# A change to a kernel

A Trainium2 kernel in Tile. Each change is traced through the code before it is run; then its result is given, and at the end why.

## The inputs

From the reference program:

~~~python
D_MODEL = 2048
BATCH = 1
SEQ = 256
DEPTH = 1
DEC_BATCH = 8
DEC_SEQ = 4
PAST_LEN = 2048
PAGE_SIZE = 128
HEAD_DIM = 128
HEADS_PER_GROUP = 4
GROUPS = ((128, 1), (512, 4), (2048, 16))
N_GROUPS = 3
N_ATT_HEADS = N_GROUPS * HEADS_PER_GROUP
ATT_WIDTH = N_ATT_HEADS * HEAD_DIM
ATT_OUT = HEADS_PER_GROUP * HEAD_DIM
BAND = 128
ATT_SCALE = HEAD_DIM ** -0.5
Q_BLOCK = 128
D_CONV = D_MODEL
CONV_W = 3
D_FF = 5632
LN_EPS = 1e-5
ALPHA = (2.0 * DEPTH) ** 0.25
BETA = (8.0 * DEPTH) ** -0.25
kernel_name = 'hybrid_shortconv_dilated_swa_convffn_step'
_drawn_inputs = setup_inputs
def setup_inputs(seed: int = 0) -> dict:
    key = jax.random.key(seed)
    ks = jax.random.split(key, 24)
    f32 = jnp.float32
    def nrm(k, shape, scale):
        return jax.random.normal(k, shape, f32) * scale
    col_scale = jnp.concatenate([jnp.full((sz,), sc, f32) for sz, sc in
                                 zip(_proj_sizes(), (BETA, 1.0, 1.0, 1.0, 1.0, BETA, 1.0, 1.0))])
    w_in = nrm(ks[0], (D_MODEL, sum(_proj_sizes())), D_MODEL ** -0.5) * col_scale
    kv_shape = lambda win: (DEC_BATCH, min(win, PAST_LEN), 2, HEADS_PER_GROUP, HEAD_DIM)
    return {
        'x_prompt': nrm(ks[1], (BATCH, SEQ, D_MODEL), 1.0),
        'x_sample': nrm(ks[2], (DEC_BATCH, DEC_SEQ, D_MODEL), 1.0),
        'state_conv_mix': nrm(ks[3], (DEC_BATCH, CONV_W - 1, D_CONV), 1.0),
        'cache_kv0': nrm(ks[4], kv_shape(GROUPS[0][0]), 1.0),
        'cache_kv1': nrm(ks[5], kv_shape(GROUPS[1][0]), 1.0),
        'cache_kv2': nrm(ks[6], kv_shape(GROUPS[2][0]), 1.0),
        'state_conv_ffn': nrm(ks[7], (DEC_BATCH, CONV_W - 1, D_FF), 1.0),
        'w_in': w_in,
        'w_conv_mix': nrm(ks[8], (CONV_W, D_CONV), CONV_W ** -0.5),
        'w_branch_a': nrm(ks[9], (D_CONV, D_MODEL), BETA * D_CONV ** -0.5),
        'w_branch_b': nrm(ks[10], (ATT_OUT, D_MODEL), BETA * ATT_OUT ** -0.5),
        'w_out': nrm(ks[11], (D_MODEL, D_MODEL), BETA * D_MODEL ** -0.5),
        'ln1_g': 1.0 + nrm(ks[12], (D_MODEL,), 0.02),
        'ln1_b': nrm(ks[13], (D_MODEL,), 0.02),
        'w_up': nrm(ks[14], (D_MODEL, 2 * D_FF), BETA * D_MODEL ** -0.5),
        'w_conv_ffn': nrm(ks[15], (CONV_W, D_FF), CONV_W ** -0.5),
        'w_down': nrm(ks[16], (D_FF, D_MODEL), BETA * D_FF ** -0.5),
        'ln2_g': 1.0 + nrm(ks[17], (D_MODEL,), 0.02),
        'ln2_b': nrm(ks[18], (D_MODEL,), 0.02),
    }
def setup_inputs(seed=0):
    import zlib
    import numpy as np
    out = dict(_drawn_inputs(seed))
    spreads = {}
    factors = {'ln1_g': 7.991, 'ln1_b': 7.592, 'ln2_g': 8.015, 'ln2_b': 8.047}
    for name, (base, spread) in spreads.items():
        noise = np.random.default_rng([zlib.crc32(name.encode()), seed]).standard_normal(out[name].shape)
        drawn = base * np.exp(spread * noise) if base else spread * noise
        out[name] = __import__('jax').numpy.asarray(drawn.astype(out[name].dtype))
    for name, factor in factors.items():
        out[name] = (out[name] * factor).astype(out[name].dtype)
    return out
~~~

## The kernel

This version passes the check below. Parts that the changes do not touch are left out, as marked.

~~~python
import math
from contextlib import ExitStack
import numpy as np
import concourse.bass as bass
import concourse.tile as tile
from concourse import mybir
from concourse._compat import with_exitstack
F32 = mybir.dt.float32
F32R = mybir.dt.float32r
AF = mybir.ActivationFunctionType
ALU = mybir.AluOpType
AX = mybir.AxisListType
PSUM = bass.MemoryType.PSUM
P = 128
D = 2048
KD = D // P
SEQ = 256
NB, NT = 8, 4
NS = NB * NT
T = SEQ + NS
H = T // 2
HG = H + 1
HX = 2 * HG + 2
FF = 5632
KF = FF // P
HK = KD // 2
THIRDS = (16, 16, 12)
NG, NH = 3, 4
DIL = (1, 4, 16)
BAND = 128
SCALE = P**-0.5
EPS = 1e-5
ALPHA = 2.0**0.25
UW = SEQ + 2 + NB * (NT + 2)
YW = UW - 2
BIG = 1e30
SW = NG * P + NG * NS
NC = 4
NI = SEQ // NC
NW = P // NC
NQ = P // 32
MB = 1 + 2 + 2
SLOPE = [[float(np.float32(2.0 ** (-8.0 * (g * NH + j + 1) / (NG * NH)))) for j in range(NH)] for g in range(NG)]
C_ID = 0
C_SB = C_ID + P
C_BM = C_SB + SW
C_TM = C_BM + NB * NS
C_M0 = C_TM + NT
C_M1 = C_M0 + NG * P
C_W = C_M1 + NG * 2 * P
R_WCM = 0
R_WCF = R_WCM + KD * 3
R_LN = R_WCF + KF * 3
R_SM = R_LN + 4 * KD
R_SF = R_SM + KD * 2 * NB
R_W = R_SF + KF * 2 * NB
NB_QKV = 3 * NG * NH
N_CT = 18
N_REST = 48
N_PIECE = 2
N_WARM = 16
PACE = 12, 13
LATER = 3
N_MOVES = 7
N_MOVES_TWO = 9
N_LATE = 3
SUM_R = 0, 1, 2, 3
SUM_ALL = 15, 4, 5, 6, 7, 12, 13, 14
AHEAD = 5
PLAIN = range(8, 12)
OUT_ORDER = (0, 1), (1, 1), (2, 1), (3, 1), (15, 1), (8, 2), (4, 2), (6, 2), (10, 2), (12, 2), (14, 1)
N_FILL = 3, 8
MEAN_HI, MEAN_LO, DEV_HI, DEV_LO = range(0, P, 32)
@with_exitstack
def layer_kernel(ctx: ExitStack, tc: tile.TileContext, ins, outs):
    nc = tc.nc
    pe, dve, act, pool, sp = nc.tensor, nc.vector, nc.scalar, nc.gpsimd, nc.sync
    big = ctx.enter_context(tc.tile_pool(name="big", bufs=1))
    wp = ctx.enter_context(tc.tile_pool(name="wp", bufs=3))
    wk = ctx.enter_context(tc.tile_pool(name="wk", bufs=2))
    ps = ctx.enter_context(tc.tile_pool(name="ps", bufs=5, space=PSUM))
    uid = [0]
    def nm(s):
        uid[0] += 1
        return f"{s}_{uid[0]}"
    def sb(pl, shape, tag, dt=F32, bufs=None):
        return pl.tile(shape, dt, tag=tag, name=nm(tag), bufs=bufs)
    def acc(half=H):
        return sb(ps, [P, half, 2], "acc")
    def h2(ap):
        return ap.rearrange("p (h a) -> p h a", h=2)
    def h3(ap):
        return ap.rearrange("p k (h a) -> p k h a", h=2)
    def t2(ap):
        return ap.rearrange("p (a h) -> p h a", h=2)
    def att(cols=512):
        return sb(ps, [P, cols], "att", bufs=2)
    def f32(ap):
        return ap.bitcast(F32)
    loads = [0]
    w_load = [None]
    steps_on = [False]
    no_sync = mybir.DependencyInfo(mybir.DependencyClass.NoSync, mybir.DependencyReason.DATA)
    def behind(i, after):
        tc.add_manual_dep(i.ins, after.ins.name, no_sync, reason="pace")
    copies = [(outs["o_rest"][n], ins["rest"][n]) for n in range(N_REST)]
    copies += [(outs["o_" + c][n], ins[c][n]) for n in range(N_CT) for c in ("ck", "cv")]
    def copy_rest(after):
        if copies:
            behind(sp.dma_start(*copies.pop()), after)
    w_split = []
    def half_block(st, k0, n):
        hi = sb(wp, [P, HK, P], "whi", F32R, bufs=4)
        lo = sb(wp, [P, HK, P], "wlo", F32R, bufs=4)
        w_split[:] = split(hi[:, :n, :], lo[:, :n, :], st[:, k0 : k0 + n, :])
        return hi, lo, n
    def weight_list():
# ... lines 118 to 134 left out
    def prepare():
        src, nk = next(w_left, (None, 0))
        if nk == 0:
            return
        st = sb(wp, [P, KD, P], "wst")
        src = src.rearrange("p (k c) -> p k c", c=P)
        loads[0] += 1
        for k0 in range(0, nk, HK if loads[0] == 1 else nk):
            k = slice(k0, k0 + (HK if loads[0] == 1 else nk))
            d = sp.dma_start(st[:, k, :], src[:, k])
        n = loads[0]
        w_load[0] = d
        if n >= 20 and n % 10 in (0, 3, 7):
            copy_rest(d)
        w_ready.append([half_block(st, k0, min(HK, nk - k0)) for k0 in range(0, nk, HK)])
    last_mm = [None]
    prompt = [None, 0]
    soon, some_time = [], []
    all_heads = [False]
    n_moves = [N_MOVES]
    def some_moves(n):
        for _ in range(n):
            for todo in (soon, some_time):
                if todo:
                    todo.pop(0)()
                    break
    def prompt_step():
        some_moves(N_LATE if all_heads[0] else n_moves[0])
        if prompt[0]:
            prompt[1] -= 1
            if prompt[1] <= 0:
                prompt[1] = next(prompt[0], None)
                if prompt[1] is None:
                    prompt[0] = None
    def product(x):
        w = w_ready.pop(0)
        if not w_ready:
            prepare()
        if steps_on[0]:
            next(steps, None)
        o = acc(x[0].shape[-1])
        mms(o, w, x)
        prompt_step()
        return o.rearrange("p a h -> p h a")
    def mms(out, w, x):
        nk = sum(n for _, _, n in w)
        k = 0
        for hi, lo, n in w:
            for c in range(n):
                xh_k, xl_k = (t[:, k].rearrange("p h a -> p a h") for t in x)
                pe.matmul(out, hi[:, c, :], xh_k, start=k == 0, stop=False)
                pe.matmul(out, hi[:, c, :], xl_k, start=False, stop=False)
                last_mm[0] = pe.matmul(out, lo[:, c, :], xh_k, start=False, stop=k == nk - 1)
                k += 1
    def split(hi, lo, src):
        return act.copy(hi, src), dve.tensor_tensor(lo, src, f32(hi), ALU.subtract)
    ones_d = sb(big, [P, P], "ones_d", F32R)
    ones_p = sb(big, [P, P], "ones_p", F32R)
    pool.memset(f32(ones_d), 1.0 / D)
    pool.memset(f32(ones_p), 1.0 / P)
    zero = nc.const_aps.tensor(0.0, [P, 1], F32)
    zeros = [zero.bitcast(F32R).broadcast_to([P, n]) for n in (P, T)]
    o = sb(ps, [P, T], "acc")
    for _ in range(N_WARM):
        pe.matmul(o, *zeros, start=True, stop=True)
    xh = sb(big, [P, KD, HX], "xh", F32R)[:, :, : 2 * HG].rearrange("p k (h a) -> p k h a", h=2)
    xl = sb(big, [P, KD, HX], "xl", F32R)[:, :, : 2 * HG].rearrange("p k (h a) -> p k h a", h=2)
    x_in = ins["x"].rearrange("p (k t) -> p k t", t=T)
    xs = sb(big, [P, KD, T], "yah")
    w_ready = []
    w_two = sb(big, [P, 2, KD, P], "dd")
    w_two_hi = sb(big, [P, 2, KD, P], "yal", F32R)
    w_two_lo = [sb(wk, [P, 2, HK, P], "cache", F32R, bufs=3) for _ in range(2)]
    w_in_two = ins["w_in"][0:2].rearrange("b p (k c) -> p b k c", c=P)
# ... lines 209 to 211 left out
    for k0 in range(0, KD, N_PIECE):
        k = slice(k0, k0 + N_PIECE)
        if k0 == N_PIECE:
            i_table = act.copy(sb(wk, [P, 2], "wgb", bufs=2), zero.broadcast_to([P, 2]))
        i_x = (sp if k0 else act).dma_start(xs[:, k], x_in[:, k])
        for b in ((0, 2),) if k0 else ((0, 1), (1, 2)):
            b = slice(*b)
            sp.dma_start(w_two[:, b, k], w_in_two[:, b, k])
        sp.dma_start(w_one[:, k], w_in_one[:, k])
    casts, rests = [], []
    for k0 in range(0, KD, N_PIECE):
        k = slice(k0, k0 + N_PIECE)
        h = slice(k0 % HK, k0 % HK + N_PIECE)
        parts = (
            (xh[:, k, :, :H], xl[:, k, :, :H], xs[:, k].rearrange("p k (a h) -> p k h a", h=2)),
# ... lines 227 to 229 left out
        if k0:
            casts += [act.copy(hi, src) for hi, lo, src in parts]
            rests += [dve.tensor_tensor(lo, src, f32(hi), ALU.subtract) for hi, lo, src in parts]
            continue
        by_k, by_block = ([tuple(t[:, e : e + 1] for t in parts[n]) for e in range(2)] for n in range(2))
        casts += [act.copy(hi, src) for hi, lo, src in by_k + [parts[2]]]
        rests += [dve.tensor_copy(hi, src) for hi, lo, src in by_block]
        rests += [
            dve.tensor_tensor(lo, src, f32(hi), ALU.subtract) for hi, lo, src in by_k + by_block + [parts[2]]
        ]
    for row in (casts, rests):
        for before, i in zip(row, row[1:]):
            behind(i, before)
    x = (xh[:, :, :, :H], xl[:, :, :, :H])
    x_gb = (xh[:, :, :, :HG], xl[:, :, :, :HG])
    def first_three():
        prepare()
        o = [acc() for _ in range(3)]
        def first_w(lo, b, k):
            if b < 2:
                return w_two_lo[k // HK][:, b, k % HK] if lo else w_two_hi[:, b, k]
            return (w_one_lo if lo else w_one_hi)[k // HK][:, k % HK]
        before = None
        for k0 in range(0, KD, N_PIECE):
            for term in range(3):
                for blocks in ((0, 1), (2,)) if k0 else ((0,), (1,), (2,)):
                    for k in range(k0, k0 + N_PIECE):
                        xk = x[term == 1][:, k].rearrange("p h a -> p a h")
                        for b in blocks:
                            i = pe.matmul(
                                o[b], first_w(term == 2, b, k), xk,
                                start=k == 0 and term == 0, stop=k == KD - 1 and term == 2,
                            )
                            if before is not None:
                                behind(i, before)
                            before = i
        return [t.rearrange("p a h -> p h a") for t in o]
    cst = sb(big, [P, C_BM], "cst")
    sel = sb(big, [P, 32], "sel")
    pa = sb(big, [P, KD * T], "yal")
    pa_at = [0]
    def pa_take(n):
        pa_at[0] += n
        return pa[:, pa_at[0] - n : pa_at[0]]
# ... lines 274 to 286 left out
    def in_q(at, n):
        return xs_flat[:, at : at + n * P].rearrange("p (b k) -> p b k", k=P)
    n = NG * SEQ
    p_two = sT, in_q(0, MB)
    homes_two = (o_two, m_all[0], oT), (in_q(n, 2), in_q(n + SEQ, 2), xs_flat[:, n + 2 * SEQ : n + 3 * SEQ])
    prm = sb(big, [P, R_W], "prm")
    ident = cst[:, C_ID : C_ID + P]
    ybh = sb(big, [P, NH, T], "ybh", F32R)
    ybl = sb(big, [P, NH, T], "ybl", F32R)
    qk_s = sb(big, [P, KF, 2 + 2 * NB], "qk_s").rearrange("p k r -> p (k r)")
    q_s, k_s = (
        qk_s[:, c * NG * NH * NS : (c + 1) * NG * NH * NS].rearrange("p (g j r) -> p g j r", g=NG, j=NH)
        for c in range(2)
    )
    v_s = sb(big, [P, NH, NG, NS], "v_s")
    def load_distances():
        for h, c0 in ((0, C_M0), (1, C_M1)):
            nk = (1 + h) * P
            m = ins["cst"][:, c0 : c0 + NG * nk].rearrange("(i c) (g k) -> c i g k", c=NC, g=NG)
            for c in range(NC):
                at = slice(c * NW, (c + 1) * NW)
                behind(sp.dma_start(m_near[h][at], m[c, :, 0]), w_load[0])
                behind(sp.dma_start(m_all[h][at], m[c, :, 1:]), w_load[0])
        for h in range(2):
            for c in range(NC):
                at = slice(c * NW, (c + 1) * NW)
                pool.tensor_copy(
                    m_far[at, h, :, : (1 + h) * NW], m_all[h][at].rearrange("p g (i c) -> p c g i", c=NC)[:, c]
                )
    def in_a_row(row):
        for before, i in zip(row, row[1:]):
            behind(i, before)
    def turned(out, src, n_in=P, n_out=P):
        for b in range(0, n_in, 32):
            for a in range(0, n_out, 32):
                behind(dve.transpose(out[b : b + 32, :, a : a + 32], src[a : a + 32, :, b : b + 32]), w_split[1])
            yield
    def to_features(j, o_two, o_squares, oT):
        squares(o_squares, o_two)
        for c in range(NC):
            to = oT.rearrange("p (a h i c) -> p a c h i", a=2, h=2, c=NC // 2)[:, c % 2, c // 2]
            for d in range(0, P, 32):
                move(some_time, (c * 32, d), to[d : d + 32], o_squares[c * 32 : (c + 1) * 32, :, d : d + 32], True)
        some_time.append(lambda: split(h2(ybh[:, j])[:, :, :P], h2(ybl[:, j])[:, :, :P], h2(oT)))
    o_next = []
    def far_keys(h, g):
        at = (1 + h) * P + (g - 1) * NI
        return slice(at, at + (1 + h) * NW)
    def output_row():
        row = []
        for j, v, p, sums, homes in o_next:
            po = sb(ps, [P, SEQ], "acc")
# ... lines 339 to 350 left out
        return row
    def squares(out, src):
        behind(dve.transpose(out, src), w_split[1])
    def move(todo, quadrants, out, src, on_dve=False):
        if len(set(quadrants)) == 1:
            pool.tensor_copy(out, src)
        elif on_dve:
            todo.append(lambda: behind(dve.tensor_copy(out, src), w_split[1]))
        else:
            todo.append(lambda: behind(act.copy(out, src), w_split[0]))
    def moved(out, src, on_dve=False):
        for a in range(0, P, 32):
            for b in range(0, P, 32):
                move(soon, (a, b), out[b : b + 32, :, a : a + 32], src[a : a + 32, :, b : b + 32], on_dve)
# ... lines 365 to 367 left out
        row = [last_mm[0]]
        for n, (j, kT, k_class) in enumerate(heads):
            s3[n] += [near_two[:, n * 2 * P : (n + 1) * 2 * P], sb(ps, [P, 3 * P], *(("att", F32, 2), ("long", F32, 1))[n])]
# ... lines 371 to 388 left out
    def no_keys():
        pool.memset(s_half[0][:, P:].rearrange("p (g k) -> p g k", g=NG - 1)[:, :, NW:], -BIG)
# ... lines 391 to 401 left out
        sums = []
# ... lines 403 to 410 left out
    def values(vT):
        squares(v_squares[:, :2], vT[:, 0, :SEQ].rearrange("p (b k) -> p b k", b=2))
        for g in range(1, NG):
            squares(
                v_squares[:, 2:, (g - 1) * NI : g * NI].rearrange("p c (h i) -> p c h i", i=32),
                vT[:, g, :SEQ].rearrange("p (h i c) -> p c h i", h=2, c=NC),
            )
    def first_head(vT):
        values(vT)
        moved(v_two[0], v_squares)
        yield 1
# ... lines 422 to 424 left out
        sums = [softmax(0, s3[0])]
# ... lines 426 to 443 left out
        sums = softmax(j, s3[0])
# ... lines 445 to 464 left out
    def far_tile(tile, w, sums, b):
        n = NH // 2
        rows = slice(b * NT, (b + 1) * NT)
        for h in range(2):
            j = slice(h * n, (h + 1) * n)
            t = tile[:, h * n_half : (h + 1) * n_half]
            yield t, t, w[:, j, rows], sums[:, j, :, rows].rearrange("p j q t -> p j t q")
    def near_tile(tile, w, sums, t, b0):
        n = NB // 4
        for h in range(2):
            b = slice(b0 + h * n, b0 + (h + 1) * n)
            yield (
                halves[h], tile[:, h * n_half : (h + 1) * n_half],
                w.rearrange("p j (b t) -> p t b j", t=NT)[:, t, b],
                sums.rearrange("p j q (b t) -> p t b j q", t=NT)[:, t, b],
            )
    def weighted(part, on_act):
        out, t, w, _ = part
        n = w.shape[1], w.shape[2], P
        o, t = (a.rearrange("p (a b c) -> p a b c", a=n[0], b=n[1]) for a in (out, t))
        if on_act:
            for a in range(n[0]):
                for b in range(n[1]):
                    behind(act.activation(o[:, a, b], t[:, a, b], AF.Copy, scale=w[:, a, b : b + 1]), w_split[0])
            return
        behind(pool.tensor_tensor(o, t, w.unsqueeze(3).broadcast_to([P, *n]), ALU.mult), w_split[1])
    def folded(part):
        t, _, _, out = part
        behind(dve.tensor_reduce(
            out, t.rearrange("p (a b q c) -> p a b q c", a=out.shape[1], b=out.shape[2], c=32), AX.X, ALU.add,
            apply_transpose=True,
        ), w_split[1])
    def sample_steps():
# ... lines 498 to 503 left out
        sums_k, sums_v = (
            [sw[i][:, at * n : (at + 1) * n].rearrange("p (j q r) -> p j q r", j=NH, q=NQ) for i, at in where]
            for where in (((1, 0), (0, 0), (0, 1)), ((0, 1), (1, 0), (1, 1)))
        )
        by_key = sw[1][:, n : n + NG * P]
        def by_row(t):
            return t.rearrange("p (j r) -> p j r", j=NH)
        def four_parts(out, sums, **flags):
            return [
                pe.matmul(by_row(out[q * 32 : (q + 1) * 32]), sel, sums[:, :, q], **flags) for q in range(NQ)
            ]
        ps_s = []
        def key_sums():
            pk = att(NG * P)
            row = []
            for g in range(NG):
                row += four_parts(pk[:, g * P : (g + 1) * P], sums_k[g], start=True, stop=True)
            some_moves(len(soon + some_time))
            all_heads[0] = True
            row = output_row() + row
            ps_s.append(att(NG * NS))
            row += [
                pe.matmul(
                    ps_s[0][j * NS : (j + 1) * NS, k * NS : (k + 1) * NS], q_s[:, k, j, :],
                    k_s[:, k, j, :], start=True, stop=True,
                )
                for k in range(NG) for j in range(NH)
            ]
            in_a_row([last_mm[0]] + row)
            act.copy(by_key, pk)
        def by_fours(blocks):
            todo = blocks()
            return lambda: next(todo, None)
        def scores_by_row():
            yield from turned(*(t[:, : NG * P].rearrange("p (g k) -> p g k", g=NG) for t in (s, by_key)))
        def scores():
            dve.tensor_tensor(s[:, : NG * P], s[:, : NG * P], sbias[:, : NG * P], ALU.add)
            dve.tensor_tensor(s[:, NG * P :], ps_s[0], sbias[:, NG * P :], ALU.add)
            st = sb(wk, [P, 4], "st", bufs=4)
            dve.reduce_max(st[:, 0:1], s, AX.X)
            dve.tensor_scalar_mul(st[:, 1:2], st[:, 0:1], -SCALE)
            act.activation(s, s, AF.Exp, bias=st[:, 1:2], scale=SCALE, accum_out=st[:, 2:3])
            dve.reciprocal(st[:, 3:4], st[:, 2:3])
            dve.tensor_scalar_mul(s, s, st[:, 3:4])
        def weights_by_key():
            blocks = sw[1][:, : (NG + 1) * P].rearrange("p (g k) -> p g k", k=P)
            for b in range(0, P, 32):
                n = NG + (b < NG * NS)
                yield from turned(s_key[b : b + 32, :n], blocks[:, :n, b : b + 32], 32)
        def new_values():
            yield from turned(vn, v_s.rearrange("p j g r -> p j (g r)"), NG * NS)
        def prompt_features():
            some_moves(len(some_time))
        def output():
            po = att(P)
            row = [last_mm[0]]
            for g in range(NG):
                row += four_parts(po, sums_v[g], start=g == 0, stop=g == NG - 1)
                if g == 0:
                    for j in range(NH):
                        at = slice(j * NS, (j + 1) * NS)
                        row += [
                            pe.matmul(
                                po[b : b + 32, at], vn[:, j, b : b + 32], sTn[:, at], start=False, stop=False,
                            )
                            for b in range(0, P, 32)
                        ]
            in_a_row(row)
            split(*(h3(t)[:, :, :, P:] for t in (ybh, ybl)), po.rearrange("p (j a h) -> p j h a", j=NH, h=2))
        for i, o in enumerate(range(0, P, 32)):
            if i == 1:
                dve.tensor_tensor(sel, ident[:, :32], ident[:, 32:64], ALU.add)
            elif i:
                dve.tensor_tensor(sel, sel, ident[:, o : o + 32], ALU.add)
        todo = {}
        def at(n, what, *args):
            todo.setdefault(n, []).append((what, args))
        tiles = {}
        def load(which, n):
            tiles[which, n] = t = sb(wk, [P, 2048], "cache", bufs=3)
            behind(sp.dma_start(t, ins[which][n]), w_load[0])
        parts = {}
        def multiply(u, h, which, n, t):
            w, sums = (q_s, sums_k) if which == "ck" else (sT.rearrange("p g (j r) -> p g j r", j=NH), sums_v)
            if h:
                pass
            elif n < 2:
                parts[u] = list(near_tile(tiles[which, n], w[:, 0], sums[0], t, n * NB // 2))
            else:
                g, b = 1 + (n - 2) // NB, (n - 2) % NB
                parts[u] = list(far_tile(tiles[which, n], w[:, g], sums[g], b))
            weighted(parts[u][h], h == 1)
        def fold(u, h):
            folded(parts[u][h])
# ... lines 598 to 601 left out
        for which, order in (("ck", far + near), ("cv", near + far)):
            for i, (n, t) in enumerate(order):
                for h in range(2):
                    when = now + (2 * i + h) * PACE[0] // PACE[1]
# ... lines 606 to 620 left out
        at(when + 3, output)
        first = {load: 0, fold: 1, scores: 3}
        for n in range(when + 4):
            for what, args in sorted(todo.get(n, ()), key=lambda a: first.get(a[0], 2)):
                what(*args)
            yield
    steps = sample_steps()
    q_first = first_three()
    for j in range(NH):
        for g in range(NG):
            q = (q_first.pop(0) if q_first else product(x)).rearrange("p h a -> p (a h)")
            act.copy(
                q_all[:, j, g].rearrange("p (h c i) -> p h c i", h=2, c=NC),
                q[:, :SEQ].rearrange("p (h i c) -> p h c i", h=2, c=NC),
            )
            act.copy(q_s[:, g, j], q[:, SEQ:])
            if j == 1 and g == 1:
                load_distances()
            elif j == 1:
                for dst, src in ((prm, ins["prm"]),) if g else ((cst, ins["cst"][:, :C_BM]),):
                    behind(sp.dma_start(dst, src), w_load[0])
            steps_on[0] = j * NG + g >= NH * NG - 1 - LATER
    for j in range(NH):
        kT, vT = (kv[:, j % 2, c] for c in range(2))
        k_class = []
        for g in range(NG):
            for t in (kT, vT):
                o = product(x).rearrange("p h a -> p a h")
                act.copy(t[:, g, :].rearrange("p (a h) -> p a h", h=2), o)
                if g and t is kT:
                    k = sb(wk, [P, YW], "cy", bufs=2) if j else sb(wk, [P, UW + 2], "u", bufs=2)
                    k_class.append(k[:, :SEQ].rearrange("p (c i) -> p c i", c=NC))
                    act.copy(k_class[-1], o.rearrange("p a h -> p (a h)")[:, :SEQ].rearrange("p (i c) -> p c i", c=NC))
        pool.tensor_copy(k_s[:, :, j, :], kT[:, :, SEQ:])
        pool.tensor_copy(v_s[:, j], vT[:, :, SEQ:])
# ... lines 656 to 664 left out
    def conv_in(u, state):
        pool.memset(u[:, 0:2], 0.0)
        tail = u[:, SEQ + 2 :].rearrange("p (b r) -> p b r", b=NB)
        pool.tensor_copy(tail[:, :, 0:2], prm[:, state : state + 2 * NB].rearrange("p (b r) -> p b r", b=NB))
        return u[:, 2 : SEQ + 2], tail[:, :, 2:]
    def conv(u, w0):
        y = sb(wk, [P, YW], "cy", bufs=2)
        act.activation(y, u[:, :YW], AF.Copy, scale=prm[:, w0 : w0 + 1])
        for i in (1, 2):
            dve.scalar_tensor_tensor(y, u[:, i : i + YW], prm[:, w0 + i : w0 + i + 1], y, ALU.mult, ALU.add)
        return y
    def of_tokens(p, s):
        return t2(p), s.rearrange("p b (r h) -> p h b r", h=2)
    def of_halves(t):
        return t[:, :, :P], t[:, :, P:].rearrange("p h (b r) -> p h b r", b=NB)
    def last_rows(dst, u):
        pool.tensor_copy(dst[:, 0:2], u[:, SEQ : SEQ + 2])
        return pool.tensor_copy(
            dst[:, 2:].rearrange("p (b r) -> p b r", b=NB),
            u[:, SEQ + 2 :].rearrange("p (b r) -> p b r", b=NB)[:, :, NT:],
        )
    def gated(out, y, o, add=None):
        yt = y[:, SEQ : SEQ + NB * (NT + 2)].rearrange("p (b r) -> p b r", b=NB)
        for a, b, c in zip(of_halves(h2(out)), of_tokens(y[:, :SEQ], yt[:, :, 2:]), of_halves(o)):
            if add is None:
                dve.tensor_tensor(a, b, c, ALU.mult)
            elif len(a.shape) == 3:
                dve.scalar_tensor_tensor(a, c, add, b, ALU.add, ALU.mult)
            else:
                for h in range(2):
                    dve.scalar_tensor_tensor(a[:, h], c[:, h], add, b[:, h], ALU.add, ALU.mult)
    cm = sb(big, [P, KD, 2 + 2 * NB], "cm")
    for i in range(KD):
        ph = product(x)
        h = sb(wk, [P, T], "h", bufs=2)
        act.copy(h2(h), ph)
        pc = product(x)
        u = sb(wk, [P, UW + 2], "u", bufs=2)
        up, us = conv_in(u[:, :UW], R_SM + i * 2 * NB)
        for a, b, c in zip(of_tokens(up, us), of_halves(h2(h)), of_halves(pc)):
            dve.tensor_tensor(a, b, c, ALU.mult)
        last_rows(cm[:, i], u[:, :UW])
        y = conv(u, R_WCM + i * 3)
        pb = product(x)
        if i == 0:
            yah, yal = (sb(big, [P, KD, T], n, F32R) for n in ("yah", "yal"))
        ya = sb(wk, [P, T], "ya", bufs=2)
        gated(ya, y, pb)
# ... lines 713 to 715 left out
    for i in range(KD):
        pg = product(x)
        sg = sb(wk, [P, T], "h", bufs=2)
        act.activation(h2(sg), pg, AF.Sigmoid)
        o = product((h3(yah), h3(yal)))
        dve.tensor_tensor(h2(ma[:, i]), h2(sg), o, ALU.mult)
    for _ in steps:
        pass
    steps_on[0] = False
    mxh = sb(big, [P, KD, T], "yah", F32R)
    mxl = sb(big, [P, KD, T], "yal", F32R)
    for i in range(KD):
        pg = product(x)
        sg = sb(wk, [P, T], "h", bufs=2)
        act.activation(h2(sg), pg, AF.Sigmoid)
        o = product((h3(ybh), h3(ybl)))
        m = sb(wk, [P, T], "ya", bufs=2)
        dve.tensor_tensor(h2(m), h2(sg), o, ALU.mult)
        pool.tensor_tensor(m, m, ma[:, i], ALU.add)
        split(mxh[:, i], mxl[:, i], m)
    dd = sb(big, [P, KD, T], "dd")
    lw = sb(wk, [P, 7, T], "cache", bufs=3)
    class Norm:
        def __init__(self, g, b, tail):
            self.g, self.b, self.tail = g, b, tail
            self.s1, self.s2, self.c = (lw[:, k] for k in range(3))
        def first(self, d):
            hi = sb(wk, [P, T], "ya", F32R, bufs=2)
            act.copy(hi, d)
            p = att(T)
            pe.matmul(p, ones_p, hi, start=True, stop=True)
            act.copy(h2(self.c) if self.tail else self.c, t2(p) if self.tail else p)
            dve.tensor_tensor(d, d, p, ALU.subtract)
        def add(self, i, d):
            last = i == KD - 1
            q = self.s2 if i == 0 else sb(wk, [P, T], "cy", bufs=2)
            act.activation(q, d, AF.Square)
            i_sum = None
            if i == 0:
                i_sum = pool.tensor_copy(self.s1, d)
            elif not last or not self.tail:
                pool.tensor_tensor(self.s1, self.s1, d, ALU.add)
                i_sum = pool.tensor_tensor(self.s2, self.s2, q, ALU.add)
            if i == KD - 2:
                act.activation(lw[:, 3, 0:1], q[:, 0:1], AF.Abs_reciprocal_sqrt)
            if i == KD - 1 - self.tail:
                self.w = w = sb(big, [P, 4, T], "ybl", F32R)
                split(w[:, 0:2], w[:, 2:4], lw[:, 0:2])
            if last:
                p = self.p1, self.p2 = att(T), att(T)
                row = [last_mm[0]]
                for k in range(4):
                    row.append(
                        pe.matmul(p[k % 2], ones_d, self.w[:, k], start=k < 2, stop=k >= 2 and not self.tail)
                    )
                if self.tail:
                    row += [pe.matmul(o, f32(ones_d), e, start=False, stop=True) for o, e in zip(p, (d, q))]
                in_a_row(row)
                last_mm[0] = row[-1]
            return i_sum
        def at(self, c, i):
            return prm[:, c + i : c + i + 1]
        def finish(self):
            mu, v, r, t = (lw[:, k] for k in range(3, 7))
            act.copy(mu, self.p1)
            act.activation(t, self.p1, AF.Square)
            dve.scalar_tensor_tensor(v, self.p2, EPS, t, ALU.add, ALU.subtract)
            act.activation(r, v, AF.Abs_reciprocal_sqrt)
            dve.tensor_tensor(t, r, r, ALU.mult)
            dve.scalar_tensor_tensor(t, t, -0.5, v, ALU.mult, ALU.mult)
            dve.scalar_tensor_tensor(r, t, 1.5, r, ALU.add, ALU.mult)
            dve.scalar_tensor_tensor(mu, mu, -1.0, r, ALU.mult, ALU.mult)
            self.r, self.nmr = r, mu
        def factors(self, w):
            g, b = (prm[:, c : c + KD] for c in (self.g, self.b))
            n = KD // 4
            for i in range(0, KD, n):
                k = slice(i, i + n)
                f = sb(wk, [P, n, P], "sw", F32R, bufs=1)
                pool.memset(f32(f), 0.0)
                act.activation(f[:, :, MEAN_HI], g[:, k], AF.Copy, scale=-1.0)
                act.activation(f[:, :, MEAN_LO], g[:, k], AF.Copy, scale=-1.0)
                dve.scalar_tensor_tensor(
                    f[:, :, MEAN_HI + 1], g[:, k], -1.0, f32(f[:, :, MEAN_HI]), ALU.mult, ALU.subtract
                )
                act.copy(f[:, :, DEV_HI], b[:, k])
                act.copy(f[:, :, DEV_LO], b[:, k])
                dve.tensor_tensor(f[:, :, DEV_HI + 1], b[:, k], f32(f[:, :, DEV_HI]), ALU.subtract)
                yield
                p = att(n * P).rearrange("p (k c) -> p k c", k=n)
                for _ in turned(p, f32(f)):
                    pass
                yield
                act.copy(w[:, k], p)
        def prepare(self, i, d, hi, lo):
            return act.activation(hi, d, AF.Copy, scale=self.at(self.g, i)), dve.scalar_tensor_tensor(
                lo, d, self.at(self.g, i), f32(hi), ALU.mult, ALU.subtract
            )
        def finish_out(self, dh, dl, d_plain, w, rows, d_last, g_last, y, out):
            mu, t, r = (lw[:, k] for k in range(2, 5))
            mean, v = self.p1, self.p2
            r0 = sb(ps, [P, T], "acc")
            in_act = [act.activation(t, mean, AF.Square), act.copy(mu, mean)]
            def lower(at, src):
                return dve.tensor_tensor(rows[at : at + 32], src[at : at + 32], f32(rows[at : at + 32]), ALU.subtract)
            in_act.append(act.copy(rows[: MEAN_LO + 32], mean[: MEAN_LO + 32]))
            in_dve = [dve.scalar_tensor_tensor(v, v, EPS, t, ALU.add, ALU.subtract)]
            in_dve.append(lower(MEAN_LO, mean))
            in_act.append(act.activation(r0, v, AF.Abs_reciprocal_sqrt))
            in_act.append(act.activation(t, r0, AF.Square))
            in_dve.append(dve.scalar_tensor_tensor(t, t, -0.5, v, ALU.mult, ALU.mult))
            in_dve.append(dve.scalar_tensor_tensor(r, t, 1.5, r0, ALU.add, ALU.mult))
            in_pe = [last_mm[0]]
            idle = sb(ps, [P, T], "long", bufs=1)
            def fill(n):
                in_pe.extend(pe.matmul(idle, ident_r, dh[:, 0], start=True, stop=True) for _ in range(n))
            def parts(i):
                o = sb(ps, [P, T], "acc")
                if i == KD - 1:
                    in_pe.append(pe.matmul(o, g_last, d_last, start=True, stop=False))
                else:
                    in_pe.append(pe.matmul(o, ident_r, dh[:, i], start=True, stop=False))
                    in_pe.append(pe.matmul(o, ident_r, dl[:, i], start=False, stop=False))
                return o
            def product_r(i, o):
                in_dve.append(dve.tensor_tensor(y[:, i], o, r, ALU.mult))
            early = [(i, parts(i)) for i in SUM_R]
            fill(N_FILL[0])
            in_pe += [pe.matmul(o, w[:, i], rows, start=False, stop=True) for i, o in early]
            fill(N_FILL[1])
            dev = mean
            for n, (i, o) in enumerate(early):
                if n == 2:
                    in_dve.append(dve.tensor_tensor(dev, v, r, ALU.mult))
                    i_dev = act.copy(rows[DEV_HI:], dev[DEV_HI:])
                product_r(i, o)
            in_dve.append(lower(DEV_LO, dev))
            def complete(i, o):
                in_pe.append(pe.matmul(o, w[:, i], rows, start=False, stop=True))
                product_r(i, o)
            late = [(i, parts(i)) for i in SUM_ALL[:AHEAD]]
            for o in late[: AHEAD - 1]:
                complete(*o)
            for n, i in enumerate(SUM_ALL[AHEAD:], AHEAD - 1):
                late.append((i, parts(i)))
                complete(*late[n])
            complete(*late[-1])
            in_pool = []
            for b, op in ((mu, ALU.subtract), (r, ALU.mult)):
                for k0 in range(0, len(PLAIN), 2):
                    k = d_plain[:, k0 : k0 + 2]
                    in_pool.append(pool.tensor_tensor(k, k, b.unsqueeze(1).broadcast_to([P, 2, T]), op))
            for k0, n in OUT_ORDER:
                for i in range(k0, k0 + n):
                    if i in SUM_R:
                        in_act.append(act.activation(y[:, i], y[:, i], AF.Identity, bias=self.at(self.b, i)))
                        if i == SUM_R[1]:
                            in_act.append(i_dev)
                    elif i in PLAIN:
                        in_act.append(act.activation(
                            y[:, i], d_plain[:, i - PLAIN[0]], AF.Identity, bias=self.at(self.b, i),
                            scale=self.at(self.g, i),
                        ))
                sp.dma_start(out[:, k0 : k0 + n, :], y[:, k0 : k0 + n, :])
            for row in (in_act, in_dve, in_pool, in_pe):
                in_a_row(row)
    n1 = Norm(R_LN, R_LN + KD, False)
    for i in range(KD):
        o = product((h3(mxh), h3(mxl)))
        xf = sb(wk, [P, T], "h", bufs=2)
        pool.tensor_tensor(h2(xf), f32(x[0][:, i]), f32(x[1][:, i]), ALU.add)
        if i == 0:
            dve.scalar_tensor_tensor(h2(dd[:, i]), h2(xf), ALPHA, o, ALU.mult, ALU.add)
            n1.first(dd[:, i])
            for c in range(2):
                split(xh[:, :, c, H], xl[:, :, c, H], prm[:, R_LN + c * KD : R_LN + (c + 1) * KD])
        else:
            dve.scalar_tensor_tensor(xf, xf, ALPHA, n1.c, ALU.mult, ALU.subtract)
            dve.tensor_tensor(h2(dd[:, i]), h2(xf), o, ALU.add)
        act.activation(x[0][:, i], h2(dd[:, i]), AF.Copy, scale=n1.at(n1.g, i))
        dve.scalar_tensor_tensor(
            x[1][:, i], h2(dd[:, i]), n1.at(n1.g, i), f32(x[0][:, i]), ALU.mult, ALU.subtract
        )
        n1.add(i, dd[:, i])
    n1.finish()
    def normed(o):
        w = sb(wk, [P, 2], "wgb", bufs=2)
        act.copy(w, o[:, :, H])
        t = sb(wk, [P, T], "h", bufs=2)
        dve.tensor_tensor(h2(t), o[:, :, :H], h2(n1.r), ALU.mult)
        dve.scalar_tensor_tensor(t, n1.nmr, w[:, 0:1], t, ALU.mult, ALU.add)
        return h2(t), w[:, 1:2]
    cf = sb(big, [P, KF, 2 + 2 * NB], "qk_s")
    f = 0
    n2 = Norm(R_LN + 2 * KD, R_LN + 3 * KD, True)
    n2_w = sb(wk, [P, KD, P], "cache", F32R, bufs=3)
    factors = n2.factors(n2_w)
    ident_r = sb(big, [P, P], "v_s", F32R)
    act.copy(ident_r, ident)
    sums = []
    for part, nf in enumerate(THIRDS):
        gh = sb(big, [P, KD, T], "yah", F32R)
        gl = sb(big, [P, KD, T], "yal", F32R)
        for k in range(nf):
            pa = product(x_gb if part == 0 else x)
            u = sb(wk, [P, UW + 2], "u", bufs=2)
            up, us = conv_in(u[:, :UW], R_SF + f * 2 * NB)
            if part == 0:
                pa, b1 = normed(pa)
                for a, b in zip(of_tokens(up, us), of_halves(pa)):
                    act.activation(a, b, AF.Identity, bias=b1)
            else:
                for a, b in zip(of_tokens(up, us), of_halves(pa)):
                    act.copy(a, b)
            i_rows = last_rows(cf[:, f], u[:, :UW])
            y = conv(u, R_WCF + f * 3)
# ... lines 932 to 942 left out
            if part == 0:
                with tc.issue_after(i_rows.ins):
                    pool.tensor_tensor(dd[:, k], dd[:, k], n1.r, ALU.mult)
                    pool.tensor_tensor(dd[:, k], dd[:, k], n1.nmr, ALU.add)
                act.activation(dd[:, k], dd[:, k], AF.Identity, bias=n1.at(n1.b, k), scale=n1.at(n1.g, k))
        if f == KF:
            sp.dma_start(outs["o_cf"].rearrange("p (k r) -> p k r", k=KF), cf)
        if f == KF:
            dh, dl = (sb(big, [P, KD, T], n, F32R) for n in ("xh", "xl"))
            n2_rows = sb(big, [P, T], "ybh", F32R)
            pool.memset(f32(n2_rows[DEV_HI:]), 0.0)
            g_last = sb(wk, [P, P], "ya", bufs=2)
            act.activation(g_last, ident, AF.Copy, scale=n2.at(n2.g, KD - 1))
            d_plain = sb(wk, [P, len(PLAIN), T], "sw", bufs=1)
        for i in range(KD):
            o = product((h3(gh), h3(gl)))
            if part == 0:
                for i_x, *before in zip(split(x[0][:, i], x[1][:, i], h2(dd[:, i])), last_split, w_split):
                    for b in before:
                        behind(i_x, b)
                dve.scalar_tensor_tensor(h2(dd[:, i]), h2(dd[:, i]), ALPHA, o, ALU.mult, ALU.add)
            elif f < KF:
                dve.tensor_tensor(h2(dd[:, i]), h2(dd[:, i]), o, ALU.add)
            else:
                if i > 0:
                    i_c = pool.tensor_tensor(dd[:, i], dd[:, i], n2.c, ALU.subtract)
                    if i > 2:
                        behind(i_c, sums[i - 3])
                by_sum = i not in PLAIN
                d = sb(wk, [P, T], "h", bufs=2) if by_sum else d_plain[:, i - PLAIN[0]]
                dve.tensor_tensor(
                    d.rearrange("p (a h) -> p a h", h=2), dd[:, i].rearrange("p (h a) -> p a h", h=2),
                    o.rearrange("p h a -> p a h"), ALU.add,
                )
                if i == 0:
                    n2.first(d)
                sums.append(n2.add(i, d))
                if by_sum and i < KD - 1:
                    n2.prepare(i, d, dh[:, i], dl[:, i])
    yf = sb(big, [P, KD, T], "yah")
    y_out = outs["o_y"].rearrange("p (k t) -> p k t", k=KD)
    n2.finish_out(dh, dl, d_plain, n2_w, n2_rows, d, g_last, yf, y_out)
def _constants():
# ... lines 986 to 993 left out
    slopes = np.array(SLOPE, np.float64)
    row = np.arange(P)
    rj, rb, rt = row // NS, row % NS // NT, row % NT
    for g in range(NG):
        i = np.arange(P)
# ... lines 999 to 1001 left out
        else:
            dist = np.broadcast_to(DIL[g] * (P - i)[None, :], (P, P))
            ok = np.ones((P, P), bool)
        v = -slopes[g][rj][:, None] * dist / SCALE
# ... lines 1006 to 1015 left out
def _blocks(w, order=None):
    k, n = w.shape
    b = w.reshape(k // P, P, n // P, P).transpose(2, 1, 0, 3)
    if order is not None:
        b = b[order]
    return np.ascontiguousarray(b).reshape(-1, P, k)
def _by_feature(a, k):
    a = a.reshape(-1, k, P)
    return a.transpose(2, 1, 0).reshape(P, -1)
def _shapes():
    return {
        "o_y": (P, KD * T),
        "o_k": (NH, P, NG * T),
        "o_v": (NH, P, NG * T),
        "o_cm": (P, KD * (2 + 2 * NB)),
        "o_cf": (P, KF * (2 + 2 * NB)),
        "o_ck": (N_CT, P, 2048),
        "o_cv": (N_CT, P, 2048),
        "o_rest": (N_REST, P, 2048),
    }
# ... lines 1036 to 1088 left out
def _collect(r):
    y = r["o_y"].reshape(P, KD, T).transpose(2, 1, 0).reshape(T, D)
    def rows(o, k):
        o = o.reshape(P, k, 2 + 2 * NB).transpose(2, 1, 0).reshape(2 + 2 * NB, k * P)
        return o[:2].reshape(1, 2, k * P), o[2:].reshape(NB, 2, k * P)
    cm_p, cm_s = rows(r["o_cm"], KD)
    cf_p, cf_s = rows(r["o_cf"], KF)
    kv = np.stack([r[n].reshape(NH, P, NG, T).transpose(2, 3, 0, 1) for n in ("o_k", "o_v")], axis=2)
    new = kv[:, SEQ:].reshape(NG, NB, NT, 2, NH, P)
# ... lines 1098 to 1105 left out
    def old(n):
        k = ck[n : n + NB].reshape(NB, P, NH, 4, P).transpose(0, 4, 3, 2, 1)
        v = cv[n : n + NB].reshape(NB, P, NH, 4, P).transpose(0, 1, 3, 2, 4)
        return np.stack([k, v], axis=3)
# ... lines 1110 to 1112 left out
    )
    kv_s = [np.concatenate([o[:, NT:], new[g]], axis=1) for g, o in enumerate((old0, old1, old2))]
    return (
        y[:SEQ].reshape(1, SEQ, D),
# ... lines 1117 to 1128 left out
def kernel(**inputs):
# ... lines 1130 to 1133 left out
    for name, a in _lay_out(inputs).items():
        a = np.ascontiguousarray(a)
        arrays[f"in_{name}"] = a
        ins[name] = nc.dram_tensor(f"in_{name}", a.shape, F32, kind="ExternalInput").ap()
    for name, shape in _shapes().items():
        outs[name] = nc.dram_tensor(f"out_{name}", shape, F32, kind="ExternalOutput").ap()
# ... lines 1140 to 1145 left out
~~~

## The check

Each version is built for the chip and then run in the instruction-level simulator with its race detector on. The run must end, and the outputs must be finite and agree with the reference within bounds. A version can fail by a data race, a semaphore race, a deadlock, NaN or inf, wrong values, a read of memory that it has not written, or a refusal by the build. The simulator fills memory that was never written with NaN and refuses most reads of bytes that still belong to an earlier tile. Tile gives a tile its slot at its first write; tiles of one tag take their slots in the order in which the code first writes them, while other ready work may be reordered; a deadlock over slots is found when the kernel is built. The race detector takes semaphore waits and drains, with what follows from them, as order. Queue order serves between TensorE's matmuls and transposes, except in the row-tile case below; on another engine it does not order a compute instruction's write after an earlier compute instruction's read, whatever the distance. It also counts as data races, when nothing orders them, two engines on one PSUM bank and 32-partition quadrant, reads included; two matmuls from different row tiles of one tiling mode into one bank and quadrant; and two Pool instructions in which different Q7 cores both read or both write the same 16 partitions, the cores being counted from each operand's start partition. A wait on an engine's compute instruction covers its earlier compute instructions. Most reads of SBUF or PSUM bytes last written under another tensor's name are refused, padding included.

## Change 1, to the kernel above

~~~diff
--- before.py
+++ after.py
@@ -66,10 +66,11 @@
 N_LATE = 3
 SUM_R = 0, 1, 2, 3
 SUM_ALL = 15, 4, 5, 6, 7, 12, 13, 14
-AHEAD = 5
+AHEAD = 3
 PLAIN = range(8, 12)
-OUT_ORDER = (0, 1), (1, 1), (2, 1), (3, 1), (15, 1), (8, 2), (4, 2), (6, 2), (10, 2), (12, 2), (14, 1)
-N_FILL = 3, 8
+OUT_ORDER = (0, 1), (1, 1), (2, 1), (3, 1), (15, 1), (4, 2), (6, 2), (12, 2), (8, 2), (14, 1), (10, 2)
+N_FILL = 6
+TQ = T // NQ
 MEAN_HI, MEAN_LO, DEV_HI, DEV_LO = range(0, P, 32)
 @with_exitstack
 def layer_kernel(ctx: ExitStack, tc: tile.TileContext, ins, outs):
@@ -758,18 +759,31 @@
                 i_sum = pool.tensor_tensor(self.s2, self.s2, q, ALU.add)
             if i == KD - 2:
                 act.activation(lw[:, 3, 0:1], q[:, 0:1], AF.Abs_reciprocal_sqrt)
-            if i == KD - 1 - self.tail:
-                self.w = w = sb(big, [P, 4, T], "ybl", F32R)
+            if last and not self.tail:
+                w = sb(big, [P, 4, T], "ybl", F32R)
                 split(w[:, 0:2], w[:, 2:4], lw[:, 0:2])
-            if last:
                 p = self.p1, self.p2 = att(T), att(T)
                 row = [last_mm[0]]
                 for k in range(4):
-                    row.append(
-                        pe.matmul(p[k % 2], ones_d, self.w[:, k], start=k < 2, stop=k >= 2 and not self.tail)
-                    )
-                if self.tail:
-                    row += [pe.matmul(o, f32(ones_d), e, start=False, stop=True) for o, e in zip(p, (d, q))]
+                    row.append(pe.matmul(p[k % 2], ones_d, w[:, k], start=k < 2, stop=k >= 2))
+                in_a_row(row)
+                last_mm[0] = row[-1]
+            elif last:
+                self.p1 = att(T)
+                self.quarters = att(TQ + T), sb(ps, [P, TQ + T], "long", bufs=1)
+                row = [last_mm[0]]
+                def by_quarters(k, src, **flags):
+                    for c in range(NQ):
+                        row.append(pe.matmul(
+                            self.quarters[k][c * 32 : (c + 1) * 32, :TQ], f32(ones_d[:, :32]),
+                            src[:, c * TQ : (c + 1) * TQ], **flags,
+                        ))
+                row.append(pe.matmul(self.p1, f32(ones_d), self.s1, start=True, stop=False))
+                for k, src in enumerate((self.s1, self.s2)):
+                    by_quarters(k, src, start=True, stop=False)
+                by_quarters(0, d, start=False, stop=True)
+                row.append(pe.matmul(self.p1, f32(ones_d), d, start=False, stop=True))
+                by_quarters(1, q, start=False, stop=True)
                 in_a_row(row)
                 last_mm[0] = row[-1]
             return i_sum
@@ -812,21 +826,30 @@
                 lo, d, self.at(self.g, i), f32(hi), ALU.mult, ALU.subtract
             )
         def finish_out(self, dh, dl, d_plain, w, rows, d_last, g_last, y, out):
-            mu, t, r = (lw[:, k] for k in range(2, 5))
-            mean, v = self.p1, self.p2
-            r0 = sb(ps, [P, T], "acc")
-            in_act = [act.activation(t, mean, AF.Square), act.copy(mu, mean)]
+            mu, r = lw[:, 2], lw[:, 4]
+            t, r0, r_q, dev_q = (lw[:, 3, k * TQ : (k + 1) * TQ] for k in range(4))
+            mean, ((mean_q, dev), (v, r_all)) = self.p1, ((k[:, :TQ], k[:, TQ:]) for k in self.quarters)
             def lower(at, src):
                 return dve.tensor_tensor(rows[at : at + 32], src[at : at + 32], f32(rows[at : at + 32]), ALU.subtract)
+            in_act = [act.activation(t, mean_q, AF.Square)]
             in_act.append(act.copy(rows[: MEAN_LO + 32], mean[: MEAN_LO + 32]))
             in_dve = [dve.scalar_tensor_tensor(v, v, EPS, t, ALU.add, ALU.subtract)]
             in_dve.append(lower(MEAN_LO, mean))
             in_act.append(act.activation(r0, v, AF.Abs_reciprocal_sqrt))
             in_act.append(act.activation(t, r0, AF.Square))
             in_dve.append(dve.scalar_tensor_tensor(t, t, -0.5, v, ALU.mult, ALU.mult))
-            in_dve.append(dve.scalar_tensor_tensor(r, t, 1.5, r0, ALU.add, ALU.mult))
+            in_dve.append(dve.scalar_tensor_tensor(r_q, t, 1.5, r0, ALU.add, ALU.mult))
+            in_dve.append(dve.tensor_tensor(dev_q, v, r_q, ALU.mult))
+            in_act.append(act.copy(mu, mean))
             in_pe = [last_mm[0]]
-            idle = sb(ps, [P, T], "long", bufs=1)
+            idle = sb(ps, [P, T], "acc")
+            def to_all(out, src):
+                for c in range(NQ):
+                    at = slice(c * 32, (c + 1) * 32)
+                    in_pe.append(pe.matmul(
+                        out[:, c * TQ : (c + 1) * TQ], ident[at, c * 32 : c * 32 + 1].broadcast_to([32, P]),
+                        src[at], start=True, stop=True,
+                    ))
             def fill(n):
                 in_pe.extend(pe.matmul(idle, ident_r, dh[:, 0], start=True, stop=True) for _ in range(n))
             def parts(i):
@@ -840,16 +863,18 @@
             def product_r(i, o):
                 in_dve.append(dve.tensor_tensor(y[:, i], o, r, ALU.mult))
             early = [(i, parts(i)) for i in SUM_R]
-            fill(N_FILL[0])
+            fill(N_FILL)
             in_pe += [pe.matmul(o, w[:, i], rows, start=False, stop=True) for i, o in early]
-            fill(N_FILL[1])
-            dev = mean
-            for n, (i, o) in enumerate(early):
-                if n == 2:
-                    in_dve.append(dve.tensor_tensor(dev, v, r, ALU.mult))
-                    i_dev = act.copy(rows[DEV_HI:], dev[DEV_HI:])
-                product_r(i, o)
+            to_all(r_all, r_q)
+            to_all(dev, dev_q)
+            in_act.append(act.copy(r[:, : T // 2], r_all[:, : T // 2]))
+            in_dve.append(dve.tensor_copy(r[:, T // 2 :], r_all[:, T // 2 :]))
+            in_act.append(act.copy(rows[DEV_HI:], dev[DEV_HI:]))
+            for o in early[:2]:
+                product_r(*o)
             in_dve.append(lower(DEV_LO, dev))
+            for o in early[2:]:
+                product_r(*o)
             def complete(i, o):
                 in_pe.append(pe.matmul(o, w[:, i], rows, start=False, stop=True))
                 product_r(i, o)
@@ -869,8 +894,6 @@
                 for i in range(k0, k0 + n):
                     if i in SUM_R:
                         in_act.append(act.activation(y[:, i], y[:, i], AF.Identity, bias=self.at(self.b, i)))
-                        if i == SUM_R[1]:
-                            in_act.append(i_dev)
                     elif i in PLAIN:
                         in_act.append(act.activation(
                             y[:, i], d_plain[:, i - PLAIN[0]], AF.Identity, bias=self.at(self.b, i),
~~~

### Trace

1. The hunks in order.
- Constants: `AHEAD` 5 to 3, `OUT_ORDER` reordered, `N_FILL` the single number 6, new `TQ = T // NQ` = 288 // 4 = 72.
- `Norm.add`: n1 splits its sums at `last`, tag "ybl". n2 gets `self.p1 = att(T)` and `self.quarters`, two [128, 360] PSUM tiles (tags "att" and "long"), written by fp32 matmuls in `by_quarters`.
- `finish_out`, head: `t, r0, r_q, dev_q` are 72-column parts of `lw[:, 3]`. `mean_q, dev` are parts of `quarters[0]` and `v, r_all` of `quarters[1]`. `idle` moves from "long" to "acc". New `to_all`.
- `finish_out`, middle: one `fill`, two `to_all` calls, `r` copied by ACT and DVE, `rows[DEV_HI:]` copied from `dev`.
- Output loop: `i_dev` leaves the `in_act` row.

2. PSUM space. The tags are acc 5, att 2, long 1, so 8 banks as before. A quarters tile is (72 + 288) × 4 = 1440 bytes, under 2048.

3. n1 path. The old condition `i == KD - 1 - self.tail` was i == 15 for n1, the same as `last`. The flags were `stop=k >= 2` there too. The instructions are identical.

4. `by_quarters` operands. For c = 0..3 the output is partitions 32c..32c+32, columns 0..72. lhsT is `f32(ones_d[:, :32])`, [128, 32], and rhs is columns 72c..72c+72, ending at 288. K is 128 throughout, so these are column tiles of one row tile. Does a later `start=True` clear an open group? The Trainium skill, page PSUM — Partial Sum Buffer, limits the clearing to the bank times the quadrants written. Each c owns its quadrant, and `p1`, `quarters[0]` and `quarters[1]` are three live tiles in three banks. The groups survive until `d` and `q` are added.

5. Values of the sums. For n2, `elif not last or not self.tail` skips i = 15, so `s1` and `s2` hold i = 0..14 and `d`, `q` supply the last term. Partition quadrant c, column a then holds the mean for token 72c + a. `t`, `v`, `r0`, `r_q` and `dev_q` are all [128, 72] in that layout and start at partition 0. The column ranges of `lw[:, 3]` are 0, 72, 144 and 216 onward, disjoint. Each part is written before it is read: `t` by Square, `r0` by `Abs_reciprocal_sqrt`, then `r_q`, then `dev_q`. Every DVE line takes `v` as its only PSUM input.

6. "acc" slots, 5. `early` takes four and `idle` the fifth. The product for i = 15 is released by the add that makes `d`, which depends on nothing in `finish_out`. `idle` is released after its six fills. `late` takes `SUM_ALL[:3]` = 15, 4, 5. Tile 15 takes the slot of `idle`, and tiles 4 and 5 need `product_r` of early 0 and 1. Those need `r`, hence `to_all(r_all, r_q)`, which stands before `parts(15)` in `in_pe`. No cycle forms. The loop then runs n = 2..6 over 6, 7, 12, 13, 14, completing late[2..6], and `complete(*late[-1])` finishes late[7] = 14. All eight are completed once.

7. "long" slot, 1. Its earlier user in `score_row` is partly left out. In the printed lines `quarters[1]` is the only late user, since `idle` has left the tag. `OUT_ORDER` covers 0, 1, 2, 3, 15, 4-5, 6-7, 12-13, 8-9, 14 and 10-11, which is all 16.

8. `to_all(r_all, r_q)` by hand.
- c = 0: lhsT `ident[0:32, 0:1]` broadcast to [32, 128], rhs `r_q[0:32]`, output `quarters[1]` columns 72..144, all 128 partitions.
- c = 1: operands on partitions 32..64, output columns 144..216.
- c = 2: partitions 64..96, columns 216..288.
- c = 3: partitions 96..128, columns 288..360.

The arithmetic is right: the identity column picks row 32c and copies it to every partition. Each `start=True` clears bits only, the group in `v` is already closed, and nothing accumulates there afterwards.

9. Which array tiles do these four use? K = 32 with operands starting at 0, 32, 64 and 96. The Trainium skill, page TensorE: Matmul & The Clock Gate, says the row tile follows the start partition of lhsT and rhs, and that matmuls in distinct row groups run concurrently, a few nanoseconds apart. So these are four row tiles of one tiling mode. M = 128, so each writes all four quadrants, and all outputs lie in one tile, bytes 288..1440 of one bank.

10. What orders c = 1 after c = 0? The four matmuls are appended back to back to `in_pe`, and `in_a_row(row)` links them through `behind`, which adds a `no_sync` edge. That fixes issue order and carries no semaphore. The output columns are disjoint, and between these two matmuls Tile gives queue order only, without a wait. c = 0 waits on DVE for `r_q`. That wait orders it after `r_q`, and it says nothing about c = 0 finishing before c = 1 starts. No other engine's instruction lies between them. The PSUM page warns that different row tiles may not touch one bank at once, that software must synchronise them, and that such writes into one bank and quadrant were measured to raise the collision error. The check does not accept queue order across row tiles. The conflict stands between c = 0 and c = 1, and again for every later pair.

11. `to_all(dev, dev_q)` repeats the pattern in `quarters[0]`, columns 72..360, four row tiles into one bank. It follows directly in `in_pe`, so it is a second instance met later.

12. The copies of `r`. `act.copy(r[:, :144], r_all[:, :144])` and `dve.tensor_copy(r[:, 144:], r_all[:, 144:])` are two engines reading the bank of `quarters[1]` on all quadrants. Both accesses belong to one tile, and Tile serialises same-bank pairs of two engines within a tensor, so a wait stands between them. The same tracking covers `act.copy(rows[DEV_HI:], dev[DEV_HI:])` against `lower(DEV_LO, dev)`, which `rows` also links by read after write. It covers the ACT read of `mean_q` against the PE writes of `dev` as well.

13. Rows. `pool.memset(f32(n2_rows[DEV_HI:]), 0.0)` writes partitions 64..128 and `act.copy(rows[: MEAN_LO + 32], ...)` writes 0..64 before the early matmuls read `rows`. The later write to `rows[DEV_HI:]` waits on those PE reads, which precede `to_all` in `in_pe`, so no cycle arises. The removed `i_dev` entry was an order edge only, and the copy is now in `in_act` directly. `mu` overwrites `lw[:, 2]` (`n2.c`) after the Pool subtractions, a tracked write after read on `lw`.

14. Weighing. Space, slots, indices, accumulation flags and values close in steps 2 to 8 and 11 to 13, apart from the row-tile pattern. The broadcast fp32 lhsT of `to_all` is a new operand form. Its dim 0 steps partitions and its start matches the rhs, and on a zero step in the stationary operand the Trainium skill does not say, so a build refusal remains a small possibility only. The fault of steps 9 and 10 does not depend on the schedule: four row tiles write one bank and quadrant with only queue order between them. The run should stop with a PSUM bank conflict at `to_all(r_all, r_q)`, between c = 0 and c = 1.

Verdict before the run: it fails with a data race (chance of passing: 10 in 100).

### Result

The version failed with a data race.

~~~text
PsumBankConflict: PSUM bank conflict (core 0): PE WRITE(long_2251_20347) and the earlier PE WRITE(long_2251_20347) both use PSUM bank 7, partitions 0-31, and nothing orders them: the earlier instruction is PE instruction #13919 and engine PE is only synchronized with PE instructions through #13900. PSUM collision: two Tensor Engine matmuls from different row tiles (stationary operands at SBUF partitions 0 and 32, tiling mode 32x128) write the same PSUM bank quadrant (partitions 0-127 and 0-127) without ordering. The PE array runs different row tiles of one tiling mode concurrently; on trn2 this is NRT error 1004 (PSUM_COLLISION) at 4 or more fp32 columns per matmul and silently wrong sums at 1-2 columns.
Prior Instruction I-20400 :  PE Matmult wait:S[DVE_49]>=1557 out=[dt.float32@long_2251_20347_set+72:[[360, 128], [1, 72]]] in=[dt.float32@cache_1058_10057_set+1008:[[2016, 32], [1, 72]], dt.float32@cst_17_179_set:[[608, 32], [0, 128]]] start_tensor_calc=True stop_tensor_calc=True tile_size=(32, 128) tile_position=(0, 0) 
Current Instruction I-20401 :  PE Matmult out=[dt.float32@long_2251_20347_set+144:[[360, 128], [1, 72]]] in=[dt.float32@cache_1058_10057_set+65520:[[2016, 32], [1, 72]], dt.float32@cst_17_179_set+19488:[[608, 32], [0, 128]]] start_tensor_calc=True stop_tensor_calc=True tile_size=(32, 128) tile_position=(32, 0) 
~~~

## Trying a fix

Steps 9 and 10 found this: I-20400 and I-20401 are c = 0 and c = 1 of `to_all(r_all, r_q)`, mode 32x128, positions (0, 0) and (32, 0), bank 7. One row tile must serve all four; the shared helper also mends step 11's `to_all(dev, dev_q)`.

~~~diff
--- before.py
+++ after.py
@@ -846,8 +846,7 @@
             def to_all(out, src):
                 for c in range(NQ):
-                    at = slice(c * 32, (c + 1) * 32)
                     in_pe.append(pe.matmul(
-                        out[:, c * TQ : (c + 1) * TQ], ident[at, c * 32 : c * 32 + 1].broadcast_to([32, P]),
-                        src[at], start=True, stop=True,
+                        out[:, c * TQ : (c + 1) * TQ], ident[:, c * 32 : c * 32 + 1].broadcast_to([P, P]),
+                        src, start=True, stop=True,
                     ))
             def fill(n):
~~~

With K = 128 every call uses the full array, so no two row tiles meet in a bank and queue order serves. Column 32c of `ident` is one only in row 32c; the other 127 products are zero because `r_q` and `dev_q` are finite on all partitions. Tiles, slots and dependencies stay the same. What remains is a fault in the later copies, products or outputs that the stopped run never reached; steps 12 and 13 make that unlikely. Chance of passing: 88 in 100.

The patched version passed the check.

The pass confirms the cause and the patch cures it: all eight `to_all` matmuls now share one row tile, where queue order serves, though this was not run on a chip. Both calls go through the one helper, so step 11's second instance is mended too, and the later copies, products and outputs are now tested. Given up is only the 32-row form of the operands; layout and values stay.

## Why change 1 failed

Different row tiles of one tiling mode may not write one PSUM bank and quadrant at once, and queue order does not part them; the PSUM page that step 10 cites gives the rule. Before the change DVE computed `r` and `dev` on all partitions and columns, so nothing had to be spread by matmuls. By that page's measurement, so wide an output would raise the collision error on a chip.

The trace in hindsight. The forecast of failure was right; steps 9 and 10 decided it. One side sentence is false, and it does not bear on the verdict. Step 5 says that every DVE line takes `v` as its only PSUM input; the line that makes `r_q` has no PSUM input, and `lower` and `product_r` read `mean`, `dev` or `o`, though no line has more than one.

The build accepted the broadcast fp32 lhsT of `to_all`, and the pass of the patched version, which keeps the zero step, settles step 14's doubt for the simulator too. No slot deadlock was found (steps 6 and 7), though step 7 rested in part on left-out lines around the earlier "long" tile. Step 12's split copy of `r` stands unchanged in the patched version and passed; Tile's same-bank tracking within one tile serialises it.

To carry over. When a change slices matmul operands to fewer than 128 partitions starting at different offsets, list the PSUM bank and quadrants that each matmul writes. Different row tiles of one tiling mode that write into one bank and quadrant need a semaphore wait or an explicit drain between them, or separate PSUM tiles; a `no_sync` order edge does not serve. Where the stationary operand selects a row, contracting over all 128 partitions keeps one row tile, provided that the other rows hold finite values.
